# A change to a kernel

A Trainium2 kernel in raw Bass for eight cores. Each change is traced through the code before it is run; then its result is given, and at the end why.

## The inputs

From the reference program:

~~~python
D_MODEL = 1024
BATCH = 8
SEQ = 4096
DEPTH = 2
DEC_BATCH = 8
DEC_SEQ = 32
PAST_LEN = 4096
CHUNK = 64
N_EVEN = (DEPTH + 1) // 2
N_ODD = DEPTH // 2
POOL_GROUPS = 4
POOL_WINDOWS = (2, 4, 8, 16)
POOL_WIDTH = D_MODEL // 2
POOL_GROUP_DIM = POOL_WIDTH // POOL_GROUPS
POOL_HIST = max(POOL_WINDOWS) - 1
ATT_WIDTH = D_MODEL // 2
ATT_HEADS = 8
ATT_HEAD_DIM = ATT_WIDTH // ATT_HEADS
LEFT_CHUNKS = 8
BAND = LEFT_CHUNKS * CHUNK
REL_CLIP = 128
ML_WIDTH = D_MODEL
ML_HEADS = 4
ML_HEAD_DIM = ML_WIDTH // ML_HEADS
EVEN_IN = 2 * POOL_WIDTH + 4 * ATT_WIDTH
ODD_IN = 5 * ML_WIDTH + 2 * ML_HEADS
RMS_EPS = 1e-6
LN_EPS = 1e-6
def setup_inputs(seed: int = 0) -> dict:
    key = jax.random.key(seed)
    ks = jax.random.split(key, 20)
    nrm = jax.random.normal
    f32 = jnp.float32
    cache_rows = min(BAND, PAST_LEN)
    b_i = 0.1 * nrm(ks[16], (N_ODD, ML_HEADS), f32)
    b_f = jnp.linspace(3.0, 6.0, ML_HEADS, dtype=f32)[None, :] + 0.1 * nrm(ks[17], (N_ODD, ML_HEADS), f32)
    return {
        "x_prompt": nrm(ks[0], (BATCH, SEQ, D_MODEL), f32),
        "x_sample": nrm(ks[1], (DEC_BATCH, DEC_SEQ, D_MODEL), f32),
        "cache_pool": nrm(ks[2], (N_EVEN, DEC_BATCH, POOL_HIST, POOL_WIDTH), f32),
        "cache_k": nrm(ks[3], (N_EVEN, DEC_BATCH, cache_rows, ATT_HEADS, ATT_HEAD_DIM), f32),
        "cache_v": nrm(ks[4], (N_EVEN, DEC_BATCH, cache_rows, ATT_HEADS, ATT_HEAD_DIM), f32),
        "state_C": 0.05 * nrm(ks[5], (N_ODD, DEC_BATCH, ML_HEADS, ML_HEAD_DIM, ML_HEAD_DIM), f32),
        "state_n": 0.5 * jnp.abs(nrm(ks[6], (N_ODD, DEC_BATCH, ML_HEADS, ML_HEAD_DIM), f32)),
        "state_m": nrm(ks[7], (N_ODD, DEC_BATCH, ML_HEADS), f32),
        "norm_pre": 1.0 + 0.05 * nrm(ks[8], (DEPTH, D_MODEL), f32),
        "norm_post": 1.0 + 0.05 * nrm(ks[9], (DEPTH, D_MODEL), f32),
        "w_in_even": nrm(ks[10], (N_EVEN, D_MODEL, EVEN_IN), f32) * D_MODEL ** -0.5,
        "w_pool_mix": nrm(ks[11], (N_EVEN, POOL_GROUPS, POOL_GROUP_DIM, POOL_GROUP_DIM), f32) * POOL_GROUP_DIM ** -0.5,
        "pool_scale": 1.0 + 0.1 * nrm(ks[12], (N_EVEN, POOL_WIDTH), f32),
        "rel_bias": 0.5 * nrm(ks[13], (N_EVEN, ATT_HEADS, 2 * REL_CLIP + 1), f32),
        "w_out_even": nrm(ks[14], (N_EVEN, POOL_WIDTH + ATT_WIDTH, D_MODEL), f32) * (POOL_WIDTH + ATT_WIDTH) ** -0.5,
        "w_in_odd": nrm(ks[15], (N_ODD, D_MODEL, ODD_IN), f32) * D_MODEL ** -0.5,
        "b_gate_odd": jnp.concatenate([b_i, b_f], axis=-1),
        "mlstm_norm": 1.0 + 0.05 * nrm(ks[18], (N_ODD, ML_WIDTH), f32),
        "w_out_odd": nrm(ks[19], (N_ODD, ML_WIDTH, D_MODEL), f32) * ML_WIDTH ** -0.5,
    }
~~~

## The kernel

This version passes the check below. Parts that the changes do not touch are left out, as marked.

~~~python
import numpy as np
from contextlib import ExitStack
import concourse.bass as bass
import concourse.mybir as mybir
from concourse.bass_utils import run_bass_kernel_spmd
F32 = mybir.dt.float32
BF16 = mybir.dt.bfloat16
ALU = mybir.AluOpType
AF = mybir.ActivationFunctionType
AX = mybir.AxisListType
D = 1024
T = 4096
NS = 32
NMT = 8
# ... lines 15 to 30 left out
    def tick(self, *key):
        self.n += self.by
        self.marks[self.flat(key)] = self.n
        return self.sem, self.by
    def at(self, *key):
        if "second" not in self.marks:
            return self.sem, 1
        return self.sem, self.marks[self.flat(key)]
# ... lines 39 to 42 left out
    def now(self):
        return self.sem, self.n
class Seq:
# ... lines 46 to 48 left out
    def wait_ge(self, sem, value):
        if self.met.get(sem.name, 0) < value:
            self.met[sem.name] = value
            self.e.wait_ge(sem, value)
class Banks:
# ... lines 54 to 58 left out
        self.before = {}
# ... lines 60 to 62 left out
        self.before[key] = [self.held[a] for a in areas if a in self.held]
# ... lines 64 to 71 left out
    def free(self, key, sigs):
        out = []
        for k in self.before[key]:
            for name, event in self.marks.get(("emptied", self.layer, k), {}).items():
                out.append(sigs[name].at(*event))
        return out
SIGNALS = (
    "pe_hT", "pe_bank", "pe_S", "pe_pv", "pe_attT", "pe_out", "pe_kT", "pe_ro", "pe_upd", "pe_outT",
    "a_sq", "a_h", "a_bank", "a_tanh", "a_exp", "a_e4", "a_post", "a_kT", "a_m", "a_C", "a_hc", "a_ctr",
    "v_const", "v_e4", "v_hT", "v_V", "v_gate", "v_pool", "v_mix", "v_PT", "v_nrm", "v_atk", "v_att", "v_y", "v_res",
# ... lines 82 to 84 left out
LOADS = (
    "d_ident", "d_gpre", "d_const", "d_x0", "d_x1", "d_xq0", "d_xq1", "d_xq2", "d_xq3", "d_y0", "d_y1", "d_y2", "d_y3", "d_o0", "d_o1", "d_bias", "d_mask", "d_small", "d_wmix",
    "d_wV", "d_wk", "d_wu", "d_wq", "d_wgp", "d_wga", "d_wout", "d_ck", "d_cv", "d_x1s",
# ... lines 88 to 94 stand in the diff
TABLED = ((0, 2, 1), None, (2, 4, 0), (1, 4, 0), (0, 3, 0))
def parts(m, j):
    return [p for p in GROUPS[j] if m or p[0] >= 0]
def groups_of(m):
    return [(hp, j) for hp in range(4) for j in range(5) if parts(m, j)]
def l0_order(banks):
# ... lines 101 to 104 left out
    def after(n, *s):
        later.append([n, s])
# ... lines 107 to 114 left out
    def dense(item):
        kind = item[0]
        if kind == "call":
            order.extend(s for s in item[1:] if s[0] != "ld" or s[1] < 4 * NMT)
            return
        banks.ring(item)
        order.append(item)
        passed()
        if kind in ("gp", "ga"):
            after(1, "gate", *item)
        elif kind == "out":
# ... lines 126 to 132 stand in the diff
        return {"hT": 0.45, "mix": 0.25, "call": 0.0, "pool_p": 0.2, "s_hT": 0.3, "kTc": 0.3, "s_cpool": 0.2, "s_mix": 0.2, "s_feat": 0.9}.get(item[0], 1.73)
    def in_proj(m):
        items = []
        for j in range(4):
            items.append(("V", m, j))
            if m == NMT - 1:
                items.append(("kt", m, j))
        for kind, cs in (("k", range(4)), ("q", range(4)), ("u", range(4)), ("ga", (0, 1)), ("gp", range(4)), ("ga", (2, 3))):
            for c in cs:
                items.append((kind, m, c))
        if m + 1 < NMT:
            g = 4 * (m + 1)
            for at, what in ((("k", m, 0), (("sq", g),)), (("k", m, 2), (("sq", g + 1),)), (("q", m, 2), (("h", g), ("ld", g + 2))),
                             (("u", m, 2), (("h", g + 1), ("ld", g + 3))), (("gp", m, 1), (("sq", g + 2),)), (("gp", m, 3), (("sq", g + 3),))):
                items.insert(items.index(at) + 1, ("call",) + what)
            if m >= 0:
                items.insert(items.index(("ga", m, 2)) + 1, ("hT", g))
                items.insert(items.index(("hT", g)) + 1, ("call", ("h", g + 2), ("ld", g + 4)))
                items.insert(items.index(("ga", m, 3)) + 1, ("hT", g + 1))
                items.insert(items.index(("hT", g + 1)) + 1, ("call", ("h", g + 3), ("ld", g + 5)))
        return items
    def spread_pool(m, items):
        at = min(2, len(items))
        items.insert(at, ("call", ("pool", m)))
        for g in range(4):
            at = min(at + (2 if g < 3 else 5), len(items))
            items.insert(at, ("call", ("pooled", m, g)) + ((("hist", m),) if g == 3 and m < NMT - 1 else ()))
# ... lines 160 to 169 stand in the diff
        items.insert(items.index(("call", ("pooled", NMT - 1, 3))) + 1, ("call", ("s_ld",)))
        return items
    def round_items(r):
        items = []
        new = in_proj(r + 1) if r + 1 < NMT else []
        g0 = 4 * (r + 1)
        if new:
            n = 4 if r + 1 == NMT - 1 else 2
            early, new = new[:n], new[n:]
            if r < 0:
                items.extend([("hT", g0), ("call", ("h", g0 + 2), ("ld", g0 + 4)), ("hT", g0 + 1), ("call", ("h", g0 + 3), ("ld", g0 + 5))])
                items.extend(early)
                items.extend([("hT", g0 + 2), ("hT", g0 + 3)])
            else:
                at = early.index(("V", r + 1, 1))
                items.extend([early[0], ("hT", g0 + 2)] + early[1:at + 1] + [("hT", g0 + 3)] + early[at + 1:])
# ... lines 186 to 188 left out
        items += new
        if 0 <= r < NMT:
# ... lines 191 to 198 stand in the diff
            first = items.index(("V", r + 1, 3)) + 1 if r + 1 < NMT else 6 if r < NMT else 0
            last = items.index(("mix", r, 0)) if r < NMT else 0
            for j in range(3, -1, -1):
# ... lines 202 to 207 left out
                items[first + (last - first) * j // 4:first + (last - first) * j // 4] = [("call",) + loads, ("out", g, 0), ("out", g, 1)]
# ... lines 209 to 217 left out
    for r in range(-1, NMT):
        items = round_items(r)
# ... lines 220 to 223 left out
        def take():
            item = items.pop(0)
            while item[0] == "out" and pending and pending[0][0] < r:
# ... lines 227 to 260 left out
    items = round_items(NMT)
    for hp in range(4):
        for item in items[3 * hp:3 * hp + 3]:
# ... lines 264 to 300 left out
def l1_order(banks):
# ... lines 302 to 309 left out
    def after(n, s):
        later.append([n, s])
    def put(s):
        kind = s[0]
# ... lines 314 to 316 left out
        if kind in ("hT", "kT", "outT", "ctr", "cin"):
            banks.ring(s)
        elif kind in DENSE and s not in banks.area:
            lead(s)
        elif kind in ("S", "gT"):
# ... lines 322 to 327 left out
        if kind in DENSE:
# ... lines 329 to 360 left out
        items = [("k", c, 0), ("k", c, 1), ("o", c, 0)]
# ... lines 362 to 414 left out
        items = dense(c, pp)
        at = steps(c, p, pp, items)
# ... lines 417 to 482 left out
def build_nc(marks):
    nc = bass.Bass("TRN2", target_bir_lowering=False)
    def din(name, shape):
        return nc.dram_tensor(name, shape, F32, kind="ExternalInput").ap()
    def dout(name, shape):
        return nc.dram_tensor(name, shape, F32, kind="ExternalOutput").ap()
# ... lines 489 to 498 left out
    w0in = din("w0in", [128, 8, 3072])
# ... lines 500 to 507 left out
    w1in = din("w1in", [128, 8, 5128])
# ... lines 509 to 528 left out
    with ExitStack() as st:
        S = {n: Sig(nc, st, n, marks) for n in SIGNALS}
        S.update({n: Sig(nc, st, n, marks, 16) for n in LOADS})
        WA = st.enter_context(nc.sbuf_tensor("WA", [128, 24576], BF16))
        WB = st.enter_context(nc.sbuf_tensor("WB", [128, 24672], BF16))
        xr = st.enter_context(nc.sbuf_tensor("xr", [128, 2, D], F32))
# ... lines 535 to 537 left out
        Wg = st.enter_context(nc.sbuf_tensor("Wg", [128, 8, 36], BF16))
        gml_t = st.enter_context(nc.sbuf_tensor("gml_t", [128, 8], F32))
        bgc = st.enter_context(nc.sbuf_tensor("bgc", [36, 1], F32))
        xq = st.enter_context(nc.sbuf_tensor("xq", [128, 2, D], F32))
        hT_qT = st.enter_context(nc.sbuf_tensor("hT_qT", [128, 8, 512], BF16))
        W1 = {kind: WA[:, n * 8192:(n + 1) * 8192].rearrange("p (k f) -> p k f", k=8) for n, kind in enumerate(EARLY_W1)}
        W1.update({kind: WB[:, n * 8192:(n + 1) * 8192].rearrange("p (k f) -> p k f", k=8) for n, kind in enumerate(LATE_W1)})
        def fence(q, layer):
            for s in S.values():
                if layer == 0 and s.name in ["d_x1s", "d_y0", "d_y1", "d_y2", "d_y3"] + ["d_w1" + kind for kind in EARLY_W1 + LATE_W1]:
                    continue
                q.wait_ge(s.sem, marks.get(("fence", layer, s.name), 0))
# ... lines 550 to 552 left out
                s.layer = layer + 1
        with ExitStack() as st0:
            def sb0(name, shape, dt=F32):
# ... lines 556 to 562 stand in the diff
            kR = WB[:, 8192:14336].rearrange("p (c b t) -> p c b t", c=4, b=12)
            Vr = WB[:, 14336:20576].rearrange("p (b h d) -> p b h d", b=12, h=8)
            gaK = WB[:, 20576:24672].rearrange("p (m c t) -> p m c t", m=2, c=4)
            h = sb0("h", [128, 2, D], BF16)
            hT = hT_qT
# ... lines 568 to 574 left out
            tg = sb0("tg", [128, 2, 512])
# ... lines 576 to 578 left out
            ysb = sb0("ysb", [128, D])
            junk = sb0("junk", [128, D], BF16)
            gpost_t = sb0("gpost_t", [128, D])
# ... lines 582 to 589 left out
            pms = sb0("pms", [128, 2, 2])
            prs = sb0("prs", [128, 2, 2])
            ostg = sb0("ostg", [128, 2, 512])
# ... lines 593 to 604 stand in the diff
            Vs = h[0:NS, 1, 0:512]
            uTf = uT[:].rearrange("p g t -> p (g t)")
            biasS_sb = uTf[:, 0:1280]
# ... lines 608 to 620 left out
            def bank(key):
                return pD[:, B.area[key][0], :]
# ... lines 623 to 628 left out
            def rows(g):
                if g == 2:
                    return ostg[:].rearrange("p a f -> p (a f)")
                if g == 3:
                    return tA[:].rearrange("p a f -> p (a f)")[:, 0:D]
# ... lines 634 to 636 left out
            def w_of(kind):
                return S["d_w" + {"kt": "k", "ut": "u"}.get(kind, kind)].at(0)
            def pe0(e):
# ... lines 640 to 643 left out
                def transposes(key, src, n, nt, done):
                    need_free(key)
                    out = bank(key).bitcast(BF16).rearrange("p (k t) -> p k t", k=8)
                    for kc in range(n):
# ... lines 648 to 663 stand in the diff
                    need_free(key)
                    for kc in range(8):
                        i = e.matmul(out=bank(key)[0:nt, :], lhsT=chunk(kc), rhs=W0out[:, kc, hf * 512:(hf + 1) * 512], start=kc == 0, stop=kc == 7)
                    i.then_inc(*S["pe_out"].tick(key))
                q.wait_ge(*S["v_const"].at("identb"))
                for s in order:
                    kind = s[0]
                    if kind == "hT":
                        q.wait_ge(*S["a_h"].at(s[1]))
                        transposes(s, h[:, s[1] % 2, :], 8, 128, "pe_hT")
                    elif kind in ("u", "q", "k", "gp"):
                        m, c = s[1:]
                        q.wait_ge(*w_of(kind))
                        q.wait_ge(*S["v_hT"].at(4 * m + 3))
                        need_free(s)
                        feat(s, bank(s), kind, c, hT).then_inc(*S["pe_bank"].tick(s))
                    elif kind in ("V", "kt", "ga"):
                        m, j = s[1:]
                        q.wait_ge(*S["v_hT"].at(4 * m + j))
                        tok(s, kind, hT[:, :, j * 128:(j + 1) * 128], 128)
                    elif kind == "mix":
# ... lines 685 to 688 left out
                        e.matmul(out=bank(s), lhsT=wmixb[:, g, :], rhs=pooledT[:, g, :], start=True, stop=True).then_inc(*S["pe_bank"].tick(s))
                    elif kind == "pool_p":
# ... lines 691 to 694 left out
                        i.then_inc(*S["pe_bank"].tick(s))
# ... lines 696 to 707 left out
                    elif kind == "pv":
# ... lines 709 to 711 left out
                        q.wait_ge(*S["v_V"].at("V", m, 3))
# ... lines 713 to 742 left out
                    elif kind == "s_cpool":
# ... lines 744 to 747 left out
                        i.then_inc(*S["pe_bank"].tick(s))
                    elif kind == "s_feat":
                        q.wait_ge(*S["v_hT"].at("s"))
# ... lines 751 to 753 left out
                        i.then_inc(*S["pe_bank"].tick(s))
                    elif kind == "s_tok":
                        tok(s, s[1], hTs, NS)
                    elif kind == "s_mix":
# ... lines 758 to 761 left out
                        i.then_inc(*S["pe_bank"].tick(s))
                    elif kind == "s_qk":
                        hp = s[1]
                        q.wait_ge(*S["a_bank"].at("kTc", 3))
                        q.wait_ge(*S["a_bank"].at("s_feat", "q"))
                        q.wait_ge(*S["a_bank"].at("s_feat", "k"))
# ... lines 768 to 798 left out
            def act0(e):
                q = Seq(e)
                def from_bank(key, out, src):
                    q.wait_ge(*S["pe_bank"].at(key))
# ... lines 803 to 814 left out
                for s in order:
# ... lines 816 to 828 left out
                    elif kind == "h":
                        g = s[1]
                        q.wait_ge(*S["g_rs"].at(g))
                        if g >= 2:
                            q.wait_ge(*S["pe_hT"].at("hT", g - 2))
                        e.activation(out=h[:, g % 2, :], in_=rows(g), func=AF.Copy, scale=rs[:, g:g + 1]).then_inc(*S["a_h"].tick(g))
                    elif kind == "u":
                        m, c = s[1:]
                        q.wait_ge(*(S["g_u"].at(m - 1) if m else S["g_set"].at("uT")))
                        from_bank(s, uT[:, c, 16:528], bank(s))
                    elif kind == "q":
# ... lines 840 to 842 left out
                        from_bank(s, qT[:, m % 2, c, :], bank(s))
                    elif kind == "k":
# ... lines 845 to 848 left out
                        from_bank(s, kR[:, c, b0:b0 + 4, :].rearrange("p b t -> p (b t)"), bank(s))
                    elif kind in ("gp", "ga"):
                        q.wait_ge(*S["pe_bank"].at(s))
                        slot = tanh_slot(s)
                        if tanh_before(s, 2) is not None:
                            q.wait_ge(*S["v_gate"].at(tanh_before(s, 2)))
                        e.activation(out=tg[:, slot, :], in_=bank(s), func=AF.Tanh, scale=0.5).then_inc(*S["a_tanh"].tick(s))
                    elif kind == "V" and s[1] == NMT - 1:
                        q.wait_ge(*S["v_V"].at(s))
                        if s[2]:
                            q.wait_ge(*S["d_o0"].at("v", s[2] - 1))
                        from_bank(s, ostg[:, 0, :], bank(s))
                    elif kind == "kt":
                        if s[2]:
# ... lines 863 to 869 stand in the diff
                        b = ex_slot[s[1:]]
                        q.wait_ge(*S["pe_S"].at(s[1:]))
                        if ex_prev[s[1:]] is not None:
# ... lines 873 to 877 left out
                        square_out(s, 128 if s[1] != "s" else NS, s[1] % 2 if s[1] != "s" else 0)
                    elif kind == "s_x":
                        q.wait_ge(*S["d_x0"].at("s"))
# ... lines 881 to 887 stand in the diff
                        e.activation(out=ES.rearrange("p h d q -> p (h d q)"), in_=biasS_sb, func=AF.Exp).then_inc(*S["a_e4"].tick("s"))
                    elif kind == "kTc":
                        q.wait_ge(*S["pe_hT"].at(s))
                        src = bank(s).bitcast(BF16).rearrange("p (k t) -> p k t", k=8)[:, 0:4, :]
                        e.copy(out=kR[:, :, 8 + s[1], :], in_=src).then_inc(*S["a_bank"].tick(s))
                        B.emptied(s, S["a_bank"], *s)
                    elif kind == "s_cpool":
# ... lines 895 to 901 stand in the diff
                            q.wait_ge(*S["pe_bank"].at(s))
                            e.activation(out=tgs[:, 0 if s[1] == "gp" else 1, :, :], in_=src, func=AF.Tanh, scale=0.5).then_inc(*S["a_tanh"].tick(s))
                    elif kind == "s_tok":
# ... lines 905 to 913 stand in the diff
                    elif kind == "s_qk":
                        hp = s[1]
# ... lines 916 to 922 left out
            tanhs = [s for s in order if s[0] in ("gp", "ga")]
# ... lines 924 to 928 left out
            def dve0(e):
                q = Seq(e)
                def pool(m):
                    q.wait_ge(*(S["a_bank"].at("u", m, 3) if m != "s" else S["a_bank"].at("s_feat", "u")))
                    if m == "s":
                        q.wait_ge(*S["a_bank"].at("s_cpool"))
                        q.wait_ge(*S["pe_bank"].at("mix", NMT - 1, 3))
                    elif m:
                        q.wait_ge(*S["pe_bank"].at("mix", m - 1, 3))
                def pooled(m, g, ut, n, first):
                    w = POOLW[g]
                    last = ut[:, g, :]
# ... lines 941 to 959 left out
                def norm(m, hp):
# ... lines 961 to 963 left out
                    q.wait_ge(*S["v_gate"].at("ga", m, 3))
# ... lines 965 to 975 left out
                def norm_s(hp):
                    q.wait_ge(*S["pe_pv"].at("s", hp))
                    e.reciprocal(out=rrs, in_=pDn[:, 0:NS]).then_inc(*S["v_nrm"].tick("rc", "s", hp))
                    q.wait_ge(*S["v_nrm"].now())
                    e.tensor_tensor(out=rrs, in0=rrs, in1=gaTs[:, hp, :], op=ALU.mult).then_inc(*S["v_nrm"].tick("rg", "s", hp))
# ... lines 981 to 983 left out
                    e.tensor_tensor(out=mixedT[:, 4 + hp, 0:NS], in0=pN[:, 0:NS], in1=rrs, op=ALU.mult).then_inc(*S["v_att"].tick("s", hp))
# ... lines 985 to 1003 left out
                def gate(s):
# ... lines 1005 to 1014 left out
                    e.scalar_tensor_tensor(out=out, in0=tg[:, tanh_slot(s), :], scalar=1.0, in1=bank(s), op0=ALU.add,
                                           op1=ALU.mult).then_inc(*S["v_gate"].tick(s))
                    B.emptied(s, S["v_gate"], *s)
                def hT_out(key, out, nt, *ev):
                    q.wait_ge(*S["pe_hT"].at(key))
                    src = bank(key).bitcast(BF16).rearrange("p (k t) -> p k t", k=8)[:, :, 0:nt]
                    e.tensor_tensor(out=out, in0=src, in1=gpre_t[:, 0, :].unsqueeze(2).to_broadcast([128, 8, nt]), op=ALU.mult).then_inc(*S["v_hT"].tick(*ev))
                    B.emptied(key, S["v_hT"], *ev)
                e4_done = False
                for s in order:
# ... lines 1025 to 1037 left out
                    elif kind == "V":
                        m, j = s[1:]
                        q.wait_ge(*S["pe_bank"].at(s))
                        if m >= 3:
                            q.wait_ge(*S["pe_pv"].at(m - 2, 3, 4))
                        e.tensor_copy(out=Vr[:, (4 * m + j) % 12, :, 0:64], in_=bank(s).rearrange("p (h d) -> p h d", d=64)).then_inc(*S["v_V"].tick(s))
# ... lines 1044 to 1051 left out
                    elif kind == "mixed":
                        m, g = s[1:]
                        key = ("mix", m, g)
                        q.wait_ge(*S["pe_bank"].at(key))
                        q.wait_ge(*S["v_gate"].at("gp", m, 3))
# ... lines 1057 to 1077 left out
                    elif kind == "attT":
# ... lines 1079 to 1082 left out
                        e.tensor_copy(out=mixedT[:, att_chunk(m, hp), :], in_=bank(s).bitcast(BF16)[:, 0:512]).then_inc(*S["v_att"].tick(m, hp))
                        B.emptied(s, S["v_att"], m, hp)
                    elif kind == "res":
# ... lines 1086 to 1091 left out
                            q.wait_ge(*S["d_xq%d" % res_at(g)].at(g))
                        e.scalar_tensor_tensor(out=x, in0=ysb[0:nt, :], scalar=prs[0:nt, par, 1:2], in1=x, op0=ALU.mult,
                                               op1=ALU.add).then_inc(*S["v_res"].tick(g))
# ... lines 1095 to 1101 stand in the diff
                        q.wait_ge(*S["v_nrm"].at("rg", NMT - 2, 3))
                        src = bank(s)[:, 0:4 * NS].rearrange("p (c t) -> p c t", c=4)
                        e.scalar_tensor_tensor(out=gpTs if s[1] == "gp" else gaTs, in0=tgs[:, 0 if s[1] == "gp" else 1, :, :], scalar=1.0, in1=src,
                                               op0=ALU.add, op1=ALU.mult).then_inc(*S["v_gate"].tick(s))
                        B.emptied(s, S["v_gate"], *s)
                    elif kind == "s_tok" and s[1] == "V":
                        q.wait_ge(*S["pe_bank"].at(s))
                        e.tensor_copy(out=Vs, in_=bank(s)[0:NS, :]).then_inc(*S["v_V"].tick("s"))
                    elif kind == "s_pool":
                        pool("s")
                    elif kind == "s_pooled":
                        pooled("s", s[1], uTs, NS, False)
                    elif kind == "s_mix":
                        q.wait_ge(*S["pe_bank"].at(s))
                        q.wait_ge(*S["v_gate"].at("s_feat", "gp"))
                        q.wait_ge(*S["pe_out"].at("out", 4 * NMT - 5, 1))
                        for g in range(4):
                            i = e.scalar_tensor_tensor(out=mixTs[:, g, :], in0=bank(s)[:, g * NS:(g + 1) * NS], scalar=pscale_t[:, g:g + 1],
# ... lines 1120 to 1131 left out
                    elif kind == "s_pv":
                        q.wait_ge(*S["v_gate"].at("s_feat", "ga"))
                        norm_s(s[1])
                fence(q, 0)
            def pool0(e):
                q = Seq(e)
                def sums(m, g, ut, n, steps):
                    q.wait_ge(*(S["a_bank"].at("u", m, 3) if m != "s" else S["a_bank"].at("s_feat", "u")))
# ... lines 1140 to 1162 left out
                def post(g, nt, par):
# ... lines 1164 to 1168 left out
                    q.wait_ge(*S["g_prs"].now())
                    before = g - 2 if g != "s" else 4 * NMT - 2
# ... lines 1171 to 1182 stand in the diff
                        e.memset(Vr[:, :, :, 64:65], 2.0).then_inc(*S["g_set"].tick("Vr"))
                e.dma_start(out=W0out[:], in_=w0out).then_inc(*S["d_wout"].tick(0))
                e.dma_start(out=wmixb[:], in_=wmix).then_inc(*S["d_wmix"].tick(0))
                for s in order:
                    if s[0] == "sq":
                        rstd(s[1], 128, s[1])
                    elif s == ("pool", 2):
# ... lines 1190 to 1192 left out
                        e.dma_start(out=Wg[:, :, 0:4], in_=w1in[:, :, 5124:5128]).then_inc(*S["d_w1g"].tick(0))
                        e.dma_start(out=Wg[:, :, 32:36], in_=w1in[:, :, 5120:5124]).then_inc(*S["d_w1g"].tick(1))
# ... lines 1195 to 1209 left out
                    elif s[0] == "s_x":
# ... lines 1211 to 1213 left out
                    elif s[0] == "s_cv":
                        q.wait_ge(*S["pe_pv"].at(NMT - 2, 3, 4))
# ... lines 1216 to 1224 stand in the diff
                        e.dma_start(out=W1["q"], in_=w1in[:, :, W1_COL["q"]:W1_COL["q"] + D]).then_inc(*S["d_w1q"].tick(0))
                    elif s == ("late_w1", "v"):
# ... lines 1227 to 1229 left out
                        e.dma_start(out=W1["v"], in_=w1in[:, :, W1_COL["v"]:W1_COL["v"] + D]).then_inc(*S["d_w1v"].tick(0))
                        e.dma_start(out=W1["out"], in_=w1out).then_inc(*S["d_w1out"].tick(0))
                    elif s[0] == "s_pool":
                        sums("s", 2, uTs, NS, range(3))
                    elif s == ("s_pooled", 2):
                        sums("s", 3, uTs, NS, range(4))
# ... lines 1236 to 1238 left out
            def sp0(e):
                q = Seq(e)
                for s in order:
# ... lines 1242 to 1250 left out
                    if kind == "V" and s[1] == 0 and s[2] == 0:
                        for dst, src in ((pscale_t[:], pscale), (corr_t, corr), (gpost_t[:], gpost[:, 0, :])):
                            e.dma_start(out=dst, in_=src).then_inc(*S["d_const"].tick("all"))
# ... lines 1254 to 1258 left out
                    elif kind == "pool" and s[1] == 2:
                        for dst, src in ((bgc[0:4, :], bgate[0:1, 4:8].rearrange("a k -> k a")), (bgc[32:36, :], bgate[0:1, 0:4].rearrange("a k -> k a")),
                                         (gml_t[:], gmlT)):
                            e.dma_start(out=dst, in_=src).then_inc(*S["d_c1"].tick("consts"))
                    elif kind == "V" and s[1] == NMT - 1:
                        j = s[2]
                        q.wait_ge(*S["a_bank"].at(s))
                        e.dma_start(out=o_v_p[j * 128:(j + 1) * 128, :], in_=ostg[:, 0, :]).then_inc(*S["d_o0"].tick("v", j))
                    elif kind == "kt":
# ... lines 1268 to 1270 left out
                    elif kind == "pool_p":
                        q.wait_ge(*S["a_bank"].at(s))
                        e.dma_start(out=o_pool_p, in_=ostg[0:15, 0, :]).then_inc(*S["d_o0"].tick("pool_p"))
                    elif kind == "xq":
# ... lines 1275 to 1277 left out
                        elif g in (4 * NMT - 6, 4 * NMT - 5):
                            q.wait_ge(*S["pe_bank"].at("ga", NMT - 1, 3))
                        else:
                            q.wait_ge(*S["d_y%d" % res_at(g)].at(g - 2 if g < 4 * NMT - 4 else g - 4))
                        e.dma_start(out=res_rows(g), in_=xp[g * 128:(g + 1) * 128, :]).then_inc(*S["d_xq%d" % res_at(g)].tick(g))
                    elif kind == "res" and s[1] != "s":
# ... lines 1284 to 1290 stand in the diff
                        q.wait_ge(*S["pe_hT"].at("kTc", 3))
                        q.wait_ge(*S["d_y0"].at(0))
                        e.dma_start(out=xr[:, 1, :], in_=x1d[0:128, :]).then_inc(*S["d_x11"].tick(0))
                    elif kind == "s_ld":
                        q.wait_ge(*S["v_pool"].at(NMT - 1, 3))
                        q.wait_ge(*S["g_sum"].at(NMT - 1, 3))
                        q.wait_ge(*S["pe_bank"].at("pool_p", NMT - 1, 0))
                        e.dma_start(out=tA[0:15, 0, 0:512], in_=cpool).then_inc(*S["d_bias"].tick("cpool"))
                        e.dma_start(out=biasS_sb, in_=biasS.rearrange("p h d q -> p (h d q)")).then_inc(*S["d_bias"].tick("s"))
                    elif kind == "s_tok":
                        which = s[1]
                        q.wait_ge(*S["a_bank"].at(s))
                        if which == "ut":
                            e.dma_start(out=o_pool_s, in_=ostg[17:32, 0, :]).then_inc(*S["d_o0"].tick("pool_s"))
                        elif which == "kt":
                            e.dma_start(out=o_k_s, in_=ostg[0:NS, 1, :]).then_inc(*S["d_o1"].tick("k_s"))
                        else:
                            e.dma_start(out=o_v_s, in_=ostg[0:NS, 0, :]).then_inc(*S["d_o0"].tick("v_s"))
                    elif kind == "res":
# ... lines 1310 to 1319 left out
        with ExitStack() as st1:
            def sb1(name, shape, dt=F32):
                return st1.enter_context(nc.sbuf_tensor(name, shape, dt))
            def ps1(name, shape, dt=F32):
                return st1.enter_context(nc.psum_tensor(name, shape, dt))
            h = sb1("h1", [128, 2, D], BF16)
            hT = sb1("hT1", [128, 8, 512], BF16)
# ... lines 1327 to 1390 left out
            def pe1(e):
# ... lines 1392 to 1401 left out
                def project(s, half):
                    kind = s[0]
                    if half == 0:
# ... lines 1405 to 1408 left out
                        else:
                            q.wait_ge(*S["v_hT"].at("l1", tile_chunks(s[1])[-1] if kind in ("q", "gate") else s[1]))
                            q.wait_ge(*(S["d_w1g"].in_layer(0, 1) if kind == "gate" else S["d_w1" + kind].in_layer(0, 0)))
                    for kc in range(4 * half, 4 * half + 4):
                        if kind == "q":
                            n = 4 * 128 if s[1] != "s" else NS
                            out, lhs, rhs = ring(s)[:, 0:n], W1["q"][:, kc, s[2] * 128:(s[2] + 1) * 128], hT[:, kc, 0:n]
                        elif kind == "gate":
                            n = 4 * 128 if s[1] != "s" else NS
                            out, lhs, rhs = ring(s)[0:36, 0:n], Wg[:, kc, :], hT[:, kc, 0:n]
                        else:
                            nt = rows_of(s[1])
                            t0 = in_tile(s[1]) * 128
                            lhs = outT[:, kc, 0:nt] if kind == "out" else hT[:, kc, t0:t0 + nt]
                            out, rhs = ring(s)[0:nt, :], W1[kind][:, kc, s[2] * 512:(s[2] + 1) * 512]
                        i = e.matmul(out=out, lhsT=lhs, rhs=rhs, start=kc == 0, stop=kc == 7)
                    if half == 1:
                        i.then_inc(*S["pe_bank"].tick(s))
                for s in order1:
# ... lines 1428 to 1492 left out
                    elif kind == "cin":
# ... lines 1494 to 1503 left out
                        i.then_inc(*S["pe_bank"].tick(s))
                    elif kind == "ctr":
# ... lines 1506 to 1515 left out
                        i.then_inc(*S["pe_bank"].tick(s))
                fence(q, 1)
            def act1(e):
                q = Seq(e)
                def from_bank(key, out, src, scale=1.0):
                    q.wait_ge(*S["pe_bank"].at(key))
                    e.activation(out=out, in_=src, func=AF.Copy, scale=scale).then_inc(*S["a_bank"].tick(key))
                    B1.emptied(key, S["a_bank"], *key)
                for s in order1:
# ... lines 1525 to 1534 left out
                    elif kind == "h":
# ... lines 1536 to 1538 left out
                        if back(c, 2) is not None:
                            q.wait_ge(*S["pe_hT"].at("hT", back(c, 2)))
# ... lines 1541 to 1564 left out
                    elif kind in ("o", "z"):
                        c, hf = s[1:]
                        nt = rows_of(c)
                        q.wait_ge(*S["pe_bank"].at(s))
# ... lines 1569 to 1616 left out
                    elif kind == "out":
                        c, hf = s[1:]
                        nt = rows_of(c)
                        q.wait_ge(*S["pe_bank"].at(s))
# ... lines 1621 to 1624 left out
                    elif kind == "ctr":
                        which, n = s[1:]
                        q.wait_ge(*S["pe_bank"].at(s))
# ... lines 1628 to 1639 left out
            def dve1(e):
# ... lines 1641 to 1644 left out
                for s in order1:
# ... lines 1646 to 1650 left out
                    if kind == "hT":
# ... lines 1652 to 1654 left out
                        q.wait_ge(*S["pe_hT"].at(s))
                        scaled_T(s, S["v_hT"], hT[:, :, t0:t0 + nt], nt, gpre_t[:, 1, :], "l1", c)
                    elif kind == "g1":
                        r = s[1]
                        n = 512 if r != "s" else NS
                        q.wait_ge(*S["pe_bank"].at("gate", r))
# ... lines 1661 to 1719 left out
                    elif kind == "v":
# ... lines 1721 to 1723 left out
                        q.wait_ge(*S["pe_bank"].at(s))
# ... lines 1725 to 1727 left out
                        e.tensor_tensor(out=wv[0:nt, sl3(c), 2 * hf:2 * hf + 2, 0:256], in0=ring(s)[0:nt, :].rearrange("p (h k) -> p h k", h=2),
                                        in1=G[:, 2 * hf:2 * hf + 2].unsqueeze(2).to_broadcast([nt, 2, 256]), op=ALU.mult).then_inc(*S["v_wv"].tick("bank", c, hf))
                        B1.emptied(s, S["v_wv"], "bank", c, hf)
                        e.tensor_copy(out=wv[0:nt, sl3(c), 2 * hf:2 * hf + 2, 256], in_=G[:, 2 * hf:2 * hf + 2]).then_inc(*S["v_wv"].tick(c, hf))
                    elif kind == "tz":
# ... lines 1733 to 1736 left out
                        e.scalar_tensor_tensor(out=tz[0:nt, hf, :], in0=tz[0:nt, hf, :], scalar=1.0, in1=ring(key)[0:nt, :], op0=ALU.add,
                                               op1=ALU.mult).then_inc(*S["v_gate"].tick(key))
                        B1.emptied(key, S["v_gate"], *key)
                    elif kind == "sg":
                        c, hf = s[1:]
                        nt = rows_of(c)
                        q.wait_ge(*S["v_gate"].at("z", c, hf))
# ... lines 1744 to 1796 left out
                    elif kind == "outT":
# ... lines 1798 to 1801 left out
                        if back(c, 1) is not None:
                            q.wait_ge(*S["pe_bank"].at("out", back(c, 1), 1))
# ... lines 1804 to 1833 left out
                    elif kind == "cin":
                        n = s[1]
                        q.wait_ge(*S["pe_bank"].at(s))
# ... lines 1837 to 1842 left out
            def pool1(e):
# ... lines 1844 to 1847 left out
                for s in order1:
# ... lines 1849 to 1877 left out
                    elif kind == "zero":
                        q.wait_ge(*S["pe_bank"].at("ctr", "s", 4))
                        e.memset(Cf[:], 0.0).then_inc(*S["g_zero"].tick(0))
                fence(q, 1)
            def sp1(e):
                q = Seq(e)
                for s in order1:
# ... lines 1885 to 1902 left out
                    elif kind == "xq":
# ... lines 1904 to 1907 left out
                        else:
                            q.wait_ge(*S["pe_bank"].at("cin", 4))
# ... lines 1910 to 1913 left out
                    elif kind == "res":
# ... lines 1915 to 1917 left out
                        dst = ys if c == "s" else yp[c * 128:(c + 1) * 128, :]
                        e.dma_start(out=dst, in_=xq[0:nt, sl2(c), :]).then_inc(*S["d_y%d" % sl2(c)].tick("l1", c))
# ... lines 1920 to 1965 left out
def kernel(x_prompt, x_sample, cache_pool, cache_k, cache_v, state_C, state_n, state_m,
# ... lines 1967 to 1999 left out
    res = run_bass_kernel_spmd(nc, in_maps, core_ids=list(range(8)))
# ... lines 2001 to 2004 left out
    pool_p = gather("pool_p", (15, 512))[None]
    k_p = gather("k_p", (512, 8, 64))[None]; v_p = gather("v_p", (512, 8, 64))[None]
    C_p = gather("C_p", (4, 256, 256))[None]; n_p = gather("n_p", (4, 256))[None]; m_p = gather("m_p", (4,))[None]
    pool_s = gather("pool_s", (15, 512))[None]
# ... lines 2009 to 2011 left out
~~~

## The check

Each version is built for the chip and then run in the instruction-level simulator with its race detector on. The run must end, and the outputs must be finite and agree with the reference within bounds. A version can fail by a data race, a semaphore race, a deadlock, NaN or inf, wrong values, a read of memory that it has not written, or a refusal by the build. The simulator fills memory that was never written with NaN and refuses most reads of bytes that still belong to an earlier tile. The race detector takes semaphore waits and drains, with what follows from them, as order. Queue order serves between TensorE's matmuls and transposes, except in the row-tile case below; on another engine it does not order a compute instruction's write after an earlier compute instruction's read, whatever the distance. It also counts as data races, when nothing orders them, two engines on one PSUM bank and 32-partition quadrant, reads included; two matmuls from different row tiles of one tiling mode into one bank and quadrant; and two Pool instructions in which different Q7 cores both read or both write the same 16 partitions, the cores being counted from each operand's start partition. A wait on an engine's compute instruction covers its earlier compute instructions. Most reads of SBUF or PSUM bytes last written under another tensor's name are refused, padding included.

## Change 1, to the kernel above

~~~diff
--- before.py
+++ after.py
@@ -88,7 +88,7 @@
     "d_c1", "d_x10", "d_x11", "d_ctr0", "d_ctr1", "d_n", "d_w1g", "d_w1k", "d_w1o", "d_w1z", "d_w1v", "d_w1q", "d_w1out",
 )
 W0_COL = {"u": 0, "q": 512, "k": 1024, "V": 1536, "gp": 2048, "ga": 2560}
-EARLY_W1 = ("k", "o", "z")
+EARLY_W1 = ("o", "k", "z")
 LATE_W1 = ("q", "v", "out")
 W1_COL = {"q": 0, "k": 1024, "v": 2048, "o": 3072, "z": 4096}
 GROUPS = (((0, 0, 4),), ((-1, 0, 4),), ((-2, 0, 3), (3, 3, 4)), ((-3, 0, 2), (2, 2, 4)), ((-4, 0, 1), (1, 1, 4)))
@@ -126,7 +126,7 @@
             after(1, "y", *item[1:])
             if item[2] == 1:
                 after(1, "rms", item[1])
-                after(2 if item[1] >= 4 * NMT - 4 else 3, "res", item[1])
+                after(2 if item[1] >= 4 * NMT - 8 else 3, "res", item[1])
         elif kind == "mix":
             after(1, "mixed", item[1], item[2])
     def cost(item):
@@ -160,10 +160,7 @@
             if g == 3:
                 items.insert(at - 3, ("call", ("sums3b", m)))
     def sample_items():
-        items = [("pool_p", NMT - 1, 0), ("s_hT",)] + [("s_feat", kind) for kind in ("q", "k", "u", "ga", "gp")]
-        items.append(("call", ("s_cv",)))
-        items += [("s_tok", kind) for kind in ("ut", "kt", "V")]
-        items.append(("call", ("early_w1",)))
+        items = [("pool_p", NMT - 1, 0), ("s_feat", "ga"), ("s_feat", "gp"), ("call", ("s_cv",)), ("call", ("early_w1", "z"))]
         items += [("kTc", blk) for blk in range(4)]
         items.append(("call", ("x1_0",)))
         spread_pool(NMT - 1, items)
@@ -191,8 +188,18 @@
             for g in range(4):
                 at = items.index((("u", r + 1, 2), ("u", r + 1, 3), ("ga", r + 1, 0), ("ga", r + 1, 1))[g]) + 1 if r + 1 < NMT else len(items)
                 items.insert(at, ("mix", r, g))
+        if r == NMT - 3:
+            items.append(("call", ("s_xl",)))
         if r == NMT - 2:
-            items.insert(len(items) - 3, ("call", ("s_x",)))
+            items.insert(items.index(("kt", r + 1, 2)) + 1, ("call", ("s_x",)))
+            items.insert(items.index(("k", r + 1, 0)), ("call", ("s_h",)))
+            items.insert(items.index(("k", r + 1, 1)) + 1, ("s_hT",))
+            at = items.index(("k", r + 1, 3)) + 1
+            items[at:at] = [("s_tok", "V"), ("s_feat", "k"), ("s_tok", "kt")]
+            items.insert(items.index(("q", r + 1, 1)) + 1, ("call", ("early_w1", "k")))
+            at = items.index(("u", r + 1, 3)) + 1
+            items[at:at] = [("s_feat", "q"), ("s_feat", "u"), ("s_tok", "ut")]
+            items.insert(items.index(("gp", r + 1, 1)) + 1, ("call", ("early_w1", "o")))
         if r == NMT - 1:
             items = sample_items() + items
         if r >= 1:
@@ -556,7 +563,7 @@
                 return st0.enter_context(nc.sbuf_tensor(name, shape, dt))
             def ps0(name, shape, dt=F32):
                 return st0.enter_context(nc.psum_tensor(name, shape, dt))
-            W0 = WA[:].rearrange("p (k f) -> p k f", k=8)
+            W0 = {kind: WA[:, 8 * co:8 * co + 4096].rearrange("p (k f) -> p k f", k=8) for kind, co in W0_COL.items()}
             W0out = sb0("W0out", [128, 8, D], BF16)
             E4 = WB[:, 0:4096].rearrange("p (h d q) -> p h d q", h=8, d=4)
             qT = WB[:, 4096:8192].rearrange("p (m c t) -> p m c t", m=2, c=4)
@@ -593,12 +600,13 @@
             xqx = hT[:].rearrange("p k t -> p (k t)").bitcast(F32).rearrange("p (a f) -> p a f", a=2)
             biasf = xq[:].rearrange("p a (h d q) -> p (a h) d q", d=2, q=128)
             maskf = ysb[:, 0:256].rearrange("p (d q) -> p d q", d=2)
-            hTs = tg[:, 0, 0:128].bitcast(BF16).rearrange("p (k t) -> p k t", k=8)
-            uTs = tg[:, 0, 128:320].rearrange("p (g t) -> p g t", g=4)
-            qTs = tg[:, 0, 320:384].bitcast(BF16).rearrange("p (g t) -> p g t", g=4)
-            kTs = tg[:, 0, 384:448].bitcast(BF16).rearrange("p (g t) -> p g t", g=4)
-            tgs = tg[:, 1, 0:256].rearrange("p (k g t) -> p k g t", k=2, g=4)
-            rrs = tg[:, 1, 256:288]
+            hTs = h[:, 1, 512:768].rearrange("p (k t) -> p k t", k=8)
+            qTs = h[:, 1, 768:896].rearrange("p (g t) -> p g t", g=4)
+            kTs = h[:, 1, 896:1024].rearrange("p (g t) -> p g t", g=4)
+            hf0 = h[:, 0, :].bitcast(F32)
+            uTs = hf0[:, 0:192].rearrange("p (g t) -> p g t", g=4)
+            tgs = hf0[:, 192:448].rearrange("p (k g t) -> p k g t", k=2, g=4)
+            rrs = hf0[:, 448:480]
             gaTs = gaK[:, 0, 0, 0:4 * NS].rearrange("p (c t) -> p c t", c=4)
             gpTs = gaK[:, 0, 1, 0:4 * NS].rearrange("p (c t) -> p c t", c=4)
             mixTs = mixedT[:, 4:8, NS:2 * NS]
@@ -648,16 +656,15 @@
                         i = e.transpose(out=out[:, kc, 0:nt], in_=src[:, kc * 128:(kc + 1) * 128], identity=identb[0:nt, 0:nt])
                     i.then_inc(*S[done].tick(key))
                 def feat(key, out, kind, c, rhs):
-                    co = W0_COL[kind] + c * 128
                     for kc in range(8):
-                        i = e.matmul(out=out, lhsT=W0[:, kc, co:co + 128], rhs=rhs[:, kc, :], start=kc == 0, stop=kc == 7)
+                        i = e.matmul(out=out, lhsT=W0[kind][:, kc, c * 128:(c + 1) * 128], rhs=rhs[:, kc, :], start=kc == 0, stop=kc == 7)
                     return i
                 def tok(key, kind, lhs, nt):
-                    co = W0_COL[{"kt": "k", "ut": "u"}.get(kind, kind)]
+                    w = W0[{"kt": "k", "ut": "u"}.get(kind, kind)]
                     q.wait_ge(*w_of(kind))
                     need_free(key)
                     for kc in range(8):
-                        i = e.matmul(out=bank(key)[0:nt, :], lhsT=lhs[:, kc, :], rhs=W0[:, kc, co:co + 512], start=kc == 0, stop=kc == 7)
+                        i = e.matmul(out=bank(key)[0:nt, :], lhsT=lhs[:, kc, :], rhs=w[:, kc, :], start=kc == 0, stop=kc == 7)
                     i.then_inc(*S["pe_bank"].tick(key))
                 def out_proj(key, hf, chunk, nt):
                     q.wait_ge(*w_of("out"))
@@ -863,7 +870,7 @@
                             q.wait_ge(*S["d_o1"].at("k", s[2] - 1))
                         from_bank(s, ostg[:, 1, :], bank(s))
                     elif kind == "pool_p":
-                        q.wait_ge(*S["d_o0"].at("v", 3))
+                        q.wait_ge(*S["d_o0"].at("pool_s"))
                         from_bank(s, ostg[0:15, 0, :], bank(s)[0:15, :])
                     elif kind == "qk":
                         m, hp, j = s[1:]
@@ -881,7 +888,9 @@
                         q.wait_ge(*S["a_sq"].now())
                         q.wait_ge(*S["a_post"].now())
                         e.activation(out=junk[0:NS, :], in_=xr[0:NS, 0, :], func=AF.Square, scale=1.0 / 32.0, accum_out=ms[0:NS, 32:33]).then_inc(*S["a_sq"].tick("s"))
+                    elif kind == "s_h":
                         q.wait_ge(*S["g_rs"].at("s"))
+                        q.wait_ge(*S["pe_hT"].at("hT", 4 * NMT - 2))
                         e.activation(out=h[0:NS, 0, :], in_=xr[0:NS, 0, :], func=AF.Copy, scale=rs[0:NS, 32:33]).then_inc(*S["a_h"].tick("s"))
                     elif kind == "s_es":
                         q.wait_ge(*S["d_bias"].at("s"))
@@ -895,7 +904,7 @@
                         from_bank(s, uTs[:, :, 1:16], bank(s)[:, 0:64].rearrange("p (g t) -> p g t", g=4)[:, :, 0:15])
                     elif kind == "s_feat":
                         src = bank(s)[:, 0:4 * NS].rearrange("p (c t) -> p c t", c=4)
-                        q.wait_ge(*S["v_gate"].at("ga", NMT - 1, 3))
+                        q.wait_ge(*S["v_hT"].at("s"))
                         if s[1] in ("u", "q", "k"):
                             from_bank(s, {"u": uTs[:, :, 16:48], "q": qTs[:, :, :], "k": kTs[:, :, :]}[s[1]], src)
                         else:
@@ -905,9 +914,9 @@
                         which = s[1]
                         if which == "V":
                             q.wait_ge(*S["v_V"].at("s"))
-                            q.wait_ge(*S["d_o0"].at("pool_s"))
+                            q.wait_ge(*S["d_o0"].at("v", 3))
                         elif which == "ut":
-                            q.wait_ge(*S["d_o0"].at("pool_p"))
+                            q.wait_ge(*S["d_o0"].at("v_s"))
                         else:
                             q.wait_ge(*S["d_o1"].at("k", 3))
                         from_bank(s, ostg[0:NS, 1 if which == "kt" else 0, :], bank(s)[0:NS, :])
@@ -1095,7 +1104,6 @@
                     elif kind == "y":
                         y(s[1], s[2], 128 if s[1] != "s" else NS)
                     elif kind == "s_hT":
-                        q.wait_ge(*S["v_gate"].now())
                         hT_out(s, hTs[:, :, :], NS, "s")
                     elif kind == "s_feat" and s[1] in ("gp", "ga"):
                         q.wait_ge(*S["a_tanh"].at(s))
@@ -1171,12 +1179,10 @@
                     if before >= 0:
                         q.wait_ge(*S["v_res"].at(before))
                     e.tensor_tensor(out=prs[0:nt, par, 1:2], in0=prs[0:nt, par, 0:1], in1=nhalf[0:nt, :], op=ALU.pow).then_inc(*S["g_prs"].tick(g))
-                def load_w(name, dst, cols):
-                    e.dma_start(out=W0[:, :, cols], in_=dst).then_inc(*S[name].tick(0))
                 e.memset(nhalf[:], -0.5).then_inc(*S["g_set"].tick("nhalf"))
                 for kind in ("V", "k", "q", "u", "gp", "ga"):
                     co = W0_COL[kind]
-                    e.dma_start(out=W0[:, :, co:co + 512], in_=w0in[:, :, co:co + 512]).then_inc(*S["d_w" + kind].tick(0))
+                    e.dma_start(out=W0[kind], in_=w0in[:, :, co:co + 512]).then_inc(*S["d_w" + kind].tick(0))
                     if kind == "V":
                         e.memset(uT[:, :, 0:16], 0.0).then_inc(*S["g_set"].tick("uT"))
                         e.memset(twos[:], 2.0).then_inc(*S["g_set"].tick("twos"))
@@ -1216,9 +1222,9 @@
                         for blk in range(4):
                             e.dma_start(out=Vr[:, 8 + blk, :, 0:64], in_=cv[blk * 128:(blk + 1) * 128, :].rearrange("p (h d) -> p h d", d=64)).then_inc(*S["d_cv"].tick(0))
                     elif s[0] == "early_w1":
-                        q.wait_ge(*S["pe_bank"].at("s_tok", "V"))
-                        for kind in EARLY_W1:
-                            e.dma_start(out=W1[kind], in_=w1in[:, :, W1_COL[kind]:W1_COL[kind] + D]).then_inc(*S["d_w1" + kind].tick(0))
+                        kind = s[1]
+                        q.wait_ge(*S["pe_bank"].at(*{"k": ("s_tok", "kt"), "o": ("s_tok", "ut"), "z": ("s_feat", "gp")}[kind]))
+                        e.dma_start(out=W1[kind], in_=w1in[:, :, W1_COL[kind]:W1_COL[kind] + D]).then_inc(*S["d_w1" + kind].tick(0))
                     elif s == ("late_w1", "q"):
                         q.wait_ge(*S["pe_S"].at(gs_all[-1]))
                         q.wait_ge(*S["v_PT"].at(gs_all[-1]))
@@ -1284,7 +1290,7 @@
                         g = s[1]
                         q.wait_ge(*S["v_res"].at(g))
                         e.dma_start(out=x1d[g * 128:(g + 1) * 128, :], in_=res_rows(g)).then_inc(*S["d_y%d" % res_at(g)].tick(g))
-                    elif kind == "s_x":
+                    elif kind == "s_xl":
                         q.wait_ge(*S["a_h"].at(4 * NMT - 2))
                         e.dma_start(out=xr[0:NS, 0, :], in_=xs).then_inc(*S["d_x0"].tick("s"))
                     elif kind == "x1_0":
~~~

### Trace

1. The diff in order.
- `EARLY_W1` becomes o, k, z: o takes WA columns 0–8191, k 8192–16383, z 16384–24575.
- `res` is delayed by 2 instead of 3 from row group 24 on.
- `sample_items` loses `s_hT`, three `s_feat` and the `s_tok`, and gains `("early_w1", "z")`.
- Round 5 appends `s_xl`; round 6 gains `s_x`, `s_h`, `s_hT`, `s_tok`, `s_feat` and two `early_w1` calls.
- `W0` becomes six contiguous blocks of WA.
- `hTs`, `qTs`, `kTs` move to h slot 1; `uTs`, `tgs`, `rrs` to h slot 0.
- `feat`, `tok` and the weight load follow the layout.
- The `ostg` waits on `d_o0` are reordered.
- ACT `s_x` is split; `s_h` gains a `pe_hT` wait; `s_feat` waits on `v_hT`.
- DVE `s_hT` loses `v_gate.now()`.
- The `early_w1` wait is made per kind; the SP load moves to `s_xl`.

2. W0 blocks. With `8 * co`, u is 0–4095, q 4096–8191, k 8192–12287, V 12288–16383, gp 16384–20479, ga 20480–24575. Each holds 8×512, so all 24576 columns are used without overlap. `feat` takes `c * 128` inside the block and `tok` all 512 columns. The load writes `W0[kind]` from the same `w0in` columns, on the Pool queue, which may cast by the Trainium skill's DMA page. The values are unchanged.

3. Does a W1 load overwrite W0 columns still in use? W1 k covers W0 k and V. Round 6 runs V and kt 0–3, k 0–3, then `("s_tok", "V"), ("s_feat", "k"), ("s_tok", "kt")`; the load waits on the `s_tok` kt. W1 o covers u and q; the order is q 0–3, u 0–3, `s_feat` q, `s_feat` u, `s_tok` ut, and it waits on ut. W1 z covers gp and ga; the last readers are `s_feat` ga and gp, and it waits on gp. The Trainium skill's TensorE page says matmuls complete in program order, so each wait covers the earlier readers. `pool_p` could read W0 u, but its matmul lines are left out; `s_ld` waits on it before writing `biasS_sb`, which is `uTf`, so it is shown as a reader of uT.

4. Insert positions in round 6 (r=6, r+1=7). `early` is V0, kt0, V1, kt1, with hT 30 and hT 31 woven in. The rest runs V2, kt2, `s_x`, V3, kt3, `s_h`, k0, k1, `s_hT`, k2, k3. Every index sought exists: kt 2 is in `new`. In round 5, h 30 and h 31 are inside `new`, and `s_xl` is appended after them.

5. The xr load. SP waits `a_h` 30, which reads slot 0 last among its row scalings, then writes `xr[0:NS, 0, :]` and ticks `d_x0`. ACT `s_x` waits `d_x0` "s". The load of group 30 finished before h 30, so `d_x0` has one DMA in flight. Closed.

6. Is h slot 0 safe for `s_h`? Group 30 sits there, read by hT 30; `q.wait_ge(*S["pe_hT"].at("hT", 4 * NMT - 2))` orders the write after that read. PE `s_hT` reads slot 0, and DVE waits `pe_hT` before it ticks `v_hT` "s". ACT `s_feat` then writes `uTs` or `tgs` after `q.wait_ge(*S["v_hT"].at("s"))`. Fp32 columns: `uTs` 0–191, `tgs` 192–447, `rrs` 448–479, all below 512 and disjoint. Column 0 of `uTs` holds older h bytes, written under the same name; `cpool` fills 1–15 and `s_feat` 16–47.

7. Slot 1. `Vs` takes 0–511, `hTs` 512–767, `qTs` 768–895, `kTs` 896–1023. The last holder is group 31, read by hT 31 in `early`. DVE writes `hTs` after `pe_hT` of `s_hT`, which follows hT 31 on PE. ACT writes `qTs` and `kTs` after `v_hT` "s", and DVE writes `Vs` after `pe_bank` of `s_tok` V. Neither aliases `tg` now, so the removed `v_gate.now()` and the replaced `v_gate` wait on ga 7,3 guard nothing that these writes touch.

8. The `d_o0` chain. V 3 → `v_s` → `pool_s` → `pool_p`. The items run `s_tok` V, `s_tok` ut (both round 6), `pool_p` (round 7). SP stores tick in that order, and each ACT copy waits for the store before it. No cycle, and one DMA in flight at a time.

9. `res` two steps on. `rms` has delay 1, so it still comes before `res`; `post` waits on `v_res` of an earlier group. An earlier `res` only brings the SP store forward, which later `xq` loads wait for. Closed.

10. Round 7 reordering. `spread_pool` makes the list pool_p, ga, pool, gp, pooled 0, s_cv, and the first `out` goes in at index 6. Before, ga stood at index 9, after that `out`. DVE's ga does `q.wait_ge(*S["v_nrm"].at("rg", NMT - 2, 3))`, its own engine's event. Could the norm of (6, 3) come later in DVE order? `while item[0] == "out" and pending and pending[0][0] < r` handles old pending groups before an `out`, so some may remain when a round begins. If pv (6, 3, 4) were still pending at index 1, DVE would wait on itself. How many groups stay pending, and when a pv is emitted, stands in lines left out (227–260). The printed lines neither prove nor exclude the cycle; it stays open as the main risk.

11. Pool waits: `early_w1` k and o follow the PE items they name in the order, and `s_cv` needs pv (6, 3, 4), whose multiplier group was issued in round 6. No printed cycle there.

12. Weighing. All moved storage is ordered: slot 0 by `pe_hT` and `v_hT`, slot 1 by `pe_hT`, WA by `pe_bank` of the last reader. The riskiest new memory access is W1 k over W0 k and V, closed by the wait on `("s_tok", "kt")`. The one remaining fault would be a hang at the earlier ga gate, which depends on lines left out. The forecast leans to a pass, with a deadlock as the rival.

Verdict before the run: it passes the check (chance of passing: 58 in 100).

### Result

The version passed the check. It also gave the right result on a Trainium2 chip.

## Why change 1 passed

A near version failed with a data race:

~~~text
RaceCondition: Single-core race (core 0)
READ(ysb) without proper synchronization with prior op WRITE(ysb) which is DVE instruction #559, but this READ is only synchronized with DVE instructions through #557.
Prior Instruction I-8083 : DVE TensorTensor out=[dt.float32@ysb_set:[[1024, 128], [1, 512]]] in=[dt.float32@pD_set:[[2048, 128], [1, 512]], dt.float32@gpost_t_set:[[1024, 128], [1, 512]]] op=AluOpType.mult  update:S[s_v_y]++1
[cut]
~~~

From that version to this one:

~~~diff
--- before.py
+++ after.py
@@ -127,5 +127,5 @@
             if item[2] == 1:
                 after(1, "rms", item[1])
-                after(2 if item[1] >= 4 * NMT - 4 else 3, "res", item[1])
+                after(2 if item[1] >= 4 * NMT - 8 else 3, "res", item[1])
         elif kind == "mix":
             after(1, "mixed", item[1], item[2])
~~~

The fragile place is the single buffer `ysb`. Each row group writes it in two halves, and `res` must read it (`in0=ysb[0:nt, :]`) before the next group's first half overwrites it. The generator's delays set that order.

The new `sample_items` has 17 entries before `("mix", r, 0)`, so the four out pairs of round 7 go in at 6, 8, 11 and 14. Between the first two pairs stand only calls: `("pooled", 7, 1)`, the `early_w1` z call and the loads call at the head of the second pair. Before the change the list had 24 entries, and two bank items, `s_feat` u and ga, stood there.

`passed()` runs before `after` registers. With no other bank item between, a delay of 3 lets the next group's half-0 `y` fall due one item before `res`. With 2, both fall due together, `res` registered first. The widened test `4 * NMT - 8` gives that to groups 24 to 27, likely round 7's.

The near version keeps 3 for them. Its message names a half-0 write of `ysb`, DVE #559, and a READ ordered only through #557. The reader is not named, but the one line that differs moves only `res`. The code of `passed` and most of `take` is left out, so attention items in the gap are not counted. The message reports the race; this version passed the simulator and, separately, a chip.

The trace in hindsight. The forecast was right, but the trace never examined the risk that the change closes. Step 9 is false: "earlier `res` only brings the SP store forward". It also puts the read of `ysb` ahead of the next group's write. Step 1, "`res` is delayed by 2 instead of 3 from row group 24 on", is false for 28 to 31, which already had 2; only 24 to 27 change. Its "round 6 gains `s_x`" is false too: round 6 already had that call, and the diff only moves it. Step 12, "The one remaining fault would be a hang", is unsupported: the trace had not examined `ysb`, on which the near version raced. Step 10's open doubt, a hang at the ga gate, did not occur. It rested on left-out lines, as did step 11's claim that the multiplier group was "issued in round 6". Step 3 reasoned about `pool_p` without its matmul lines.

To carry over. When work is taken out of a round whose item count sets the spacing of other items, recount the items between successive uses of each single buffer against the delays counted in those items.
